# A change to a kernel

A Trainium2 kernel in raw Bass. Each change is traced through the code before it is run; then its result is given, and at the end why.

## The inputs

From the reference program:

~~~python
D_MODEL = 1024
BATCH = 1
SEQ = 128
DEPTH = 2
DEC_BATCH = 1
DEC_SEQ = 256
PAST_LEN = 128
GRID_W = 64
N_A_LAYERS = (DEPTH + 1) // 2
N_C_LAYERS = DEPTH // 2
MIX_W = D_MODEL
A_W = MIX_W // 2
HD_A = 64
H_A = A_W // HD_A
W_LORA = 64
A_LORA = 64
G_LORA = 128
A_COLS = 3 * A_W + 2 * W_LORA + 2 * A_LORA + G_LORA
B_W = MIX_W - A_W
H_B = 4
GD_B = B_W // H_B
CHUNK = 128
AB_COLS = A_COLS + 2 * B_W
CONV_W = 31
CONV_HALF = CONV_W // 2
N_KEYS = 128
N_EXPERTS = N_KEYS * N_KEYS
PEER_HEADS = 8
PEER_TOPK = 16
D_QUERY = 256
D_HALF = D_QUERY // 2
PEER_BLOCK = 128
EPS = 1e-6
LN_EPS = 1e-5
GN_EPS = 64e-5
kernel_name = 'hybrid_rwkv7_gmlp_conformer_peer_dit_step'
~~~

The reference program's inputs, by name, type and shape:

~~~text
x_prompt: float32 [1, 128, 1024]
x_sample: float32 [1, 256, 1024]
state_rwkv: float32 [1, 1, 2, 8, 64, 64]
c: float32 [1, 1024]
c_ctx: float32 [1024]
w_mod: float32 [2, 1024, 6144]
b_mod: float32 [2, 6144]
norm1: float32 [2, 1024]
norm2: float32 [2, 1024]
norm_f: float32 [1024]
w_in_ab: float32 [1, 1024, 2944]
mu_a: float32 [1, 1920]
w0: float32 [1, 2, 512]
w2: float32 [1, 2, 64, 512]
a0: float32 [1, 2, 512]
a2: float32 [1, 2, 64, 512]
g2: float32 [1, 128, 512]
k_k: float32 [1, 512]
k_a: float32 [1, 512]
r_k: float32 [1, 512]
lnx_g: float32 [1, 512]
lnx_b: float32 [1, 512]
lnv_g: float32 [1, 512]
lnv_b: float32 [1, 512]
w_s: float32 [1, 4, 128, 128]
b_s: float32 [1, 4, 128]
w_out_ab: float32 [1, 1024, 1024]
w_pw1: float32 [1, 1024, 2048]
b_pw1: float32 [1, 2048]
conv_k: float32 [1, 31, 1024]
conv_b: float32 [1, 1024]
lnc_g: float32 [1, 1024]
lnc_b: float32 [1, 1024]
w_pw2: float32 [1, 1024, 1024]
b_pw2: float32 [1, 1024]
w_query: float32 [2, 1024, 2048]
sub_keys: float32 [2, 2, 128, 128]
expert_u: float32 [2, 16384, 1024]
expert_v: float32 [2, 16384, 1024]
~~~

## The kernel

This version passes the check below. Parts that the changes do not touch are left out, as marked.

~~~python
from contextlib import ExitStack
import numpy as np
import concourse.bass as bass
from concourse import mybir
P = 128
D = 1024
DC = D // P
T_CTX, T_LAT = 128, 256
T = T_CTX + T_LAT
TB = T // P
GROUPS = ((0, T_CTX), (T_CTX, T))
A_W = 512
HEAD = 64
NP_ = A_W // P
A_CH = 15
IN_CH = 23
CHUNK = 64
NCH = T // CHUNK
TS = T + 1
LAT0 = T_CTX + 1
CONV_W, HALO = 31, 15
ROW = 64
NROW = T // ROW
# ... lines 24 to 30 stand in the diff
QT = 4
JQ = NK // QT
GRP = T // JQ
SEQ_TILES = 16 + NK * 2
# ... lines 35 to 56 left out
def offsets(entries):
# ... lines 58 to 60 left out
        at += n
# ... lines 62 to 70 stand in the diff
    _at += _n
# ... lines 72 to 77 stand in the diff
N_START = len(START)
# ... lines 79 to 85 left out
def val(i, a, b):
    return i * a + b
class Steps:
    def __init__(self, eng, sem):
        self.eng, self.sem, self.n = eng, sem, 0
    def mark(self, ins):
        self.n += 1
        ins.then_inc(self.sem, 1)
    def settle(self):
        self.eng.wait_ge(self.sem, self.n)
    def link(self, ins):
        self.mark(ins)
        self.settle()
# ... lines 99 to 133 left out
def build_trunk(nc, x_t, small_d, mixer_d, w_tiles, e_u, e_v, y_t, s_new, dbg=None):
    ctx = ExitStack()
    with ctx:
        def sb(name, cols, dt=F32):
            return ctx.enter_context(nc.sbuf_tensor(name, [P, cols], dt))
        def sem(name):
            return ctx.enter_context(nc.semaphore(name))
        x_sb = sb("x_sb", DC * T)
        x3 = x_sb[:, :].rearrange("p (c t) -> p c t", t=T)
        ring = sb("ring", RING * D)
# ... lines 144 to 150 left out
        with ExitStack() as mixers:
            h_sb = mixers.enter_context(nc.sbuf_tensor("h_sb", [P, DC * T + 4], F32))
            smallm = mixers.enter_context(nc.sbuf_tensor("smallm", [P, NMIXER], F32))
            arena = mixers.enter_context(nc.sbuf_tensor("arena", [P, ARENA], F32))
        h3 = h_sb[:, 0:DC * T].rearrange("p (c t) -> p c t", t=T)
        split = sb("split", SPLIT * 2 * D, F32R)
# ... lines 157 to 167 left out
        bank = [ctx.enter_context(nc.psum_tensor("bank%d" % i, [P, 512], F32)) for i in range(8)]
        def sm(name, a=0, b=None):
            buf, at = (small, SM) if name in SM else (smallm, MX)
            o, n = at[name]
            return buf[:, o + a:o + (n if b is None else b)]
# ... lines 173 to 177 left out
        s_x = sem("x_landed")
        s_small = sem("small_landed")
        w_land = [sem("w_landed%d" % i) for i in range(RING)]
        dense_used = sem("dense_tile_used")
        tile_used = sem("split_tile_used")
        hi_ready = sem("tile_rounded")
        lo_ready = sem("tile_rest_ready")
        s_mixer = sem("mixer_consts_landed")
        row_ready = sem("mod_rows_evacuated")
# ... lines 187 to 192 left out
        s_out = sem("stores_landed")
# ... lines 194 to 199 left out
        mod_added = sem("mod_bias_added")
        sq_ready = sem("squares_ready")
        ss_ready = sem("mean_square_ready")
        rt_ready = sem("root_ready")
# ... lines 204 to 221 left out
        st_in = sem("stat_inputs")
        st_mm = sem("stat_products")
        st_rt = sem("stat_roots")
        gm_t = sem("gmlp_transposed")
        gm_te = sem("gmlp_transposed_evac")
# ... lines 227 to 232 stand in the diff
        res_done = sem("residual_added")
        glu_g = sem("glu_gate_ready")
        glu_done = sem("glu_done")
        conv_tap = sem("conv_taps_added")
# ... lines 237 to 264 left out
        zs = ar(o, A_CH * TS).rearrange("p (c t) -> p c t", t=TS); o += A_CH * TS
        ZP = o
# ... lines 267 to 273 left out
        yb = h_sb[:, 1540:1540 + 4 * T].rearrange("p (c t) -> p c t", t=T)
# ... lines 275 to 284 left out
        at_, bt_, kt_, rt_ = (c4(take(1540)) for _ in range(4))
# ... lines 286 to 298 left out
        gy = at_
        gq = bt_
        gmean = kt_
        ya3 = ar(ZP + 1540, 4 * T)
        zc = ar(0, DC * NROW * ROWP).rearrange("p (c r t) -> p c r t", c=DC, t=ROWP)
        CO = DC * NROW * ROWP
        acc = ar(CO, DC * T).rearrange("p (c t) -> p c t", t=T)
        acq = ar(CO + 3072, DC * T).rearrange("p (c t) -> p c t", t=T)
        accs = ar(CO + 6144, DC * T).rearrange("p (c t) -> p c t", t=T)
# ... lines 308 to 336 left out
        both = take(4096)
# ... lines 338 to 357 left out
        def row(a, m):
            return a[:, m, :].rearrange("p (r t) -> p r t", t=ROW)
        block = ctx.enter_context(nc.Block())
        @block.sync
        def _(sp):
# ... lines 363 to 367 left out
            def load(n, src):
                m = n - RING
                if m < 0:
                    put(n, src, None, 0)
                elif m < N_DENSE0:
                    put(n, src, dense_used, dense(m))
                elif m < POS["pw1"]:
                    put(n, src, lo_ready, m - N_DENSE0 + 1)
                elif m < POS["peer1"]:
                    put(n, src, dense_used, dense(m))
                else:
                    put(n, src, lo_ready, SEQ_TILES + m - POS["peer1"] + 1)
            def experts(l, wq):
# ... lines 381 to 384 left out
                for first, uq, vq, _ in PHASES:
                    kinds = [(e_u, uq)] * (uq is not None) + [(e_v, vq)] * (vq is not None)
                    steps = 4 // len(kinds)
                    with sp.Fori(0, JQ // steps) as it:
                        for k in range(4):
                            src, q = kinds[k % len(kinds)]
                            j = val(it, steps, q * JQ + k // len(kinds))
# ... lines 392 to 403 stand in the diff
                             .rearrange("p (q i) -> p q i", i=HEAD)).then_inc(s_out, 16)
            experts(0, T_Q0)
            for n in range(POS["pw1"], POS["peer1"]):
                load(n, w_tiles[n - POS["pw1"] + T_PW1])
# ... lines 408 to 417 left out
        def _(pool):
            pool.memset(zp[:, :, 0:1], 0.0).then_inc(pool_init, 1)
            pool.memset(zp[:, :, T_CTX + 1:T_CTX + 2], 0.0).then_inc(pool_init, 1)
            pool.memset(zp[:, :, TS + 1:TS + 2], 0.0).then_inc(pool_init, 1)
            pool.memset(epsb[:, 0:1], EPS).then_inc(pool_init, 1)
# ... lines 423 to 440 stand in the diff
            for m in range(DC):
# ... lines 442 to 453 left out
        def _(act):
            st = Steps(act, a_step)
            norm_n = [0]
            def mod_evac(k):
                act.wait_ge(dense_used, dense(POS["mod%d" % k] + 7))
                if k >= 2:
# ... lines 460 to 467 stand in the diff
                sq3, h3, root = norm_bufs(which)[:3]
                for c in range(DC):
                    if ready is not None:
                        act.wait_ge(ready, count(c))
                    act.activation(sq3[:, c, :], x3[:, c, :], ACT.Square).then_inc(sq_ready, 1)
                act.wait_ge(ss_ready, u + 1)
# ... lines 474 to 479 stand in the diff
                            ins = act.activation(h3[:, c, a:b], sq3[:, c, a:b], ACT.Identity,
                                                 scale=scale5[:, l, which, c, g:g + 1],
# ... lines 482 to 489 stand in the diff
            act.wait_ge(s_small, 16)
            act.activation(silc[:, :], sm("cvec"), ACT.Silu).then_inc(silc_ready, 1)
# ... lines 492 to 498 stand in the diff
                ps = bank[m % 4]
                if m < A_CH:
                    st.mark(act.activation(zp[:, m, 1:1 + T_CTX], ps[:, 0:T_CTX], ACT.Copy))
                    act.activation(zp[:, m, 1 + LAT0:1 + TS], ps[:, T_CTX:T], ACT.Copy).then_inc(z_evac, 1)
                else:
                    dst = gu[:, m - 15, :] if m < 19 else gv[:, m - 19, :]
                    act.activation(dst, ps[:, 0:T], ACT.Copy).then_inc(z_evac, 1)
            for g in range(4):
                act.wait_ge(st_in, g + 1)
                act.activation(gs[:, g, :], gc[:, g, :], ACT.Square).then_inc(act_ready, 1)
# ... lines 509 to 514 stand in the diff
            act.wait_ge(zs_ready, A_CH)
            act.wait_ge(gm_ev, 4)
            act.activation(th, zs[:, 12, :], ACT.Tanh).then_inc(act_ready, 1)
# ... lines 518 to 524 stand in the diff
            for d in range(2):
# ... lines 526 to 537 left out
                act.activation(rt_, tmp3, ACT.Exp, scale=-DECAY).then_inc(ex_ready, 1)
# ... lines 539 to 545 stand in the diff
                    act.wait_ge(rw_mm, j + 1)
# ... lines 547 to 564 left out
                    else:
                        act.activation(dst, ps[:, :], ACT.Copy).then_inc(rw_evA, 1)
            act.wait_ge(st_in, 5)
            act.activation(gq, gy, ACT.Square).then_inc(act_ready, 1)
            for p in range(4):
# ... lines 570 to 587 stand in the diff
                    if kind == "q":
                        if j >= 2:
                            act.wait_ge(s_mm, 16 * l + j - 1)
                        act.activation(q_sb[:, j % 2, :], bank[j % 2][:, 0:T], ACT.Copy).then_inc(q_evac, 1)
# ... lines 592 to 672 left out
            for c in range(DC):
                act.wait_ge(st_in, 6 + c)
                act.activation(acq[:, c, :], accs[:, c, :], ACT.Square).then_inc(act_ready, 1)
            act.wait_ge(st_mm, 18)
            act.activation(lroot, bank[5][:, 0:T], ACT.Sqrt, bias=epsb[:, 1:2]).then_inc(st_rt, 1)
            for c in range(DC):
# ... lines 679 to 685 stand in the diff
                    act.wait_ge(res_done, DC + m - 1)
# ... lines 687 to 693 stand in the diff
        def _(pe):
            norm_n = [0]
            def landed(n):
                pe.wait_ge(w_land[n % RING], 16 * (n // RING + 1))
            def wt(n, c):
                o = (n % RING) * D + c * P
                return ring[:, o:o + P]
# ... lines 701 to 708 left out
            def linear(n, out, rhs, ready=None, before=0):
                landed(n)
                for c in range(DC):
                    if ready is not None:
                        pe.wait_ge(ready, before + c + 1)
                    mm = pe.matmul(out, wt(n, c), rhs[c], start=(c == 0), stop=(c == DC - 1))
# ... lines 715 to 719 left out
            sil = silc[:, :].rearrange("p (c g) -> p c g", g=2)
            def mod_rows(k):
                if k >= 2:
                    pe.wait_ge(row_ready, k - 1)
                for c in range(DC):
                    n = POS["mod%d" % k] + c
# ... lines 726 to 732 stand in the diff
                pe.wait_ge(row_ready, k + 1)
                if k >= 1:
                    pe.wait_ge(mod_added, k)
                for c in range(8):
                    o = MOD_COL + 2 * c
                    mm = pe.matmul(bank[7][:, o:o + 2], mrow[:, (k % 2) * D + c * P:(k % 2) * D + (c + 1) * P],
                                   sm("ident", 0, 2)[0:2], start=True, stop=True)
                mm.then_inc(row_mm, 1)
# ... lines 741 to 746 left out
            for m in range(IN_CH):
                if m >= 4:
# ... lines 749 to 760 stand in the diff
                    mm = pe.transpose(bank[g][:, b * P:(b + 1) * P], gc[:, g, b * P:(b + 1) * P], sm("ident"))
                mm.then_inc(gm_t, 1)
            for g in range(4):
                pe.wait_ge(gm_te, g + 1)
                for b in range(3):
                    out = bank[4 + g][:, b * P:(b + 1) * P]
                    pe.matmul(out, gtok[:, g * T + b * P:g * T + (b + 1) * P], sm("w_sT", g * P, (g + 1) * P),
                              start=True, stop=False)
# ... lines 769 to 782 stand in the diff
                q = slice(d * 64, d * 64 + 64)
# ... lines 784 to 788 left out
                for p in range(4):
                    pe.matmul(bank[p][:, 0:TS], sm("w2", p * P, (p + 1) * P)[q], th[q], start=True, stop=True)\
                      .then_inc(lw_mm, 1)
# ... lines 792 to 801 stand in the diff
                        continue
# ... lines 803 to 901 left out
            for p in range(4):
                pe.matmul(bank[p][:, 0:TS], sm("head_sum"), tmp0[:, p, :], start=True, stop=True).then_inc(kk_ss, 1)
            pe.wait_ge(st_rt, 8)
# ... lines 905 to 919 stand in the diff
                    o = (2 * ((E0 + e) % SPLIT) + x) * D
                    return split[:, o + a:o + b]
                def product(e, out, chunks):
                    for c in chunks:
                        for x, y in ((0, 0), (0, 1), (1, 0)):
                            mm = pe.matmul(out, part(e, x, c * P, (c + 1) * P), hp4[:, y, c, :],
# ... lines 926 to 1004 left out
                for c in range(DC):
                    if c >= 2:
                        pe.wait_ge(out_used, 16 * l + 2 * c - 2)
                    for b in range(3):
                        mm = pe.transpose(bank[6 + c % 2][:, b * P:(b + 1) * P], otok[:, b, c * P:(c + 1) * P],
# ... lines 1010 to 1013 left out
            def mean(c):
                pe.wait_ge(conv_done, c + 1)
                return pe.matmul(bank[4][:, 0:T], sm("mean_d"), acc[:, c, :], start=(c == 0), stop=(c == DC - 1))
            pe.wait_ge(out_used, 16)
            for m in range(8):
                for w in range(2):
                    if m >= 2:
# ... lines 1021 to 1046 stand in the diff
        def _(dve):
# ... lines 1048 to 1065 left out
            def mod_add(k):
                dve.wait_ge(row_mm, k + 1)
                o = MOD_COL
                dve.tensor_tensor(modv[:, 16 * k:16 * k + 16].rearrange("p (c g) -> p c g", g=2),
                                  bank[7][:, o:o + 16].rearrange("p (c g) -> p c g", g=2),
                                  sm("b_mod", 8 * k, 8 * k + 8).unsqueeze(2).to_broadcast([P, 8, 2]), ALU.add)\
                   .then_inc(mod_added, 1)
                dve.wait_ge(mod_added, k + 1)
                l, n = k // 6, k % 6 // 3
                if k % 3 == 1:
                    dve.scalar_tensor_tensor(
                        scale5[:, l, n], mod4[:, l, 24 * n + 8:24 * n + 16], 1.0,
                        sm("norm%d" % (n + 1), 8 * l, 8 * l + 8).unsqueeze(2).to_broadcast([P, 8, 2]),
                        ALU.add, ALU.mult).then_inc(mod_ready, 1)
            for k in range(6):
# ... lines 1081 to 1087 stand in the diff
                z = zp[:, m, 1:1 + TS]
                st.link(dve.tensor_tensor(t, zp[:, m, 0:TS], zp[:, m, 2:2 + TS], ALU.add))
                st.link(dve.scalar_tensor_tensor(t, t, 0.5, z, ALU.mult, ALU.subtract))
# ... lines 1091 to 1101 left out
            for g in range(4):
                dve.wait_ge(gm_mm, g + 1)
                dve.tensor_tensor(yb[:, g, :], gu[:, g, :], bank[4 + g][:, 0:T], ALU.mult).then_inc(gm_ev, 1)
            dve.wait_ge(zs_ready, A_CH)
            for p in range(4):
# ... lines 1107 to 1112 stand in the diff
            dve.scalar_tensor_tensor(nkk, nkk, -1.0, tmp1, ALU.mult, ALU.mult).then_inc(lw_sum, 1)
            dve.memset(ysum[:, :, T_CTX:LAT0], 0.0)
            for d in range(2):
                dve.wait_ge(lw_ev, 8 * d + 8)
                step = 1 if d == 0 else -1
                for p in range(4):
                    ins = dve.tensor_tensor_scan(tmp3[:, p, ::step], sm("keep", d * TS, (d + 1) * TS)[:, ::step],
# ... lines 1120 to 1141 left out
                st.mark(dve.tensor_copy(pC3[:, 2:6, :], rt_[:, :, LAT0 + off:TS:CHUNK].rearrange("p q c -> p c q")))
                st.mark(dve.tensor_tensor(bt_, bt_, kt_, ALU.mult))
                st.settle()
# ... lines 1145 to 1151 stand in the diff
                def band(lev):
                    o = (d * 6 + lev) * 64
                    return sm("bands", o, o + 64).unsqueeze(1).to_broadcast([P, 8, 64])
                for j, (dd, name, g, e) in enumerate(RW_JOBS):
# ... lines 1156 to 1200 left out
                    else:
                        s = g
                        n = len(SCAN[d][s])
                        for ci, (chain, c) in enumerate(SCAN[d][s]):
# ... lines 1205 to 1209 left out
                            else:
                                ins = dve.tensor_tensor(y, y, yp, ALU.add)
# ... lines 1212 to 1217 left out
            for p in range(4):
                ins = dve.tensor_scalar(tmp0[:, p, :], tmp0[:, p, :], sm("r_k", p, p + 1), None, ALU.mult)
            ins.then_inc(sc_ready, 1)
            for p in range(4):
                dve.wait_ge(st_mm, 8 + p + 1)
# ... lines 1223 to 1245 stand in the diff
                                                   x3[:, c, a:b], ALU.mult, ALU.add)
                    if done is not None:
                        ins.then_inc(done, 1)
                return ins
            for m in range(8):
                dve.wait_ge(dense_used, dense(POS["out"] + m))
# ... lines 1252 to 1258 stand in the diff
                st.settle()
                for r, v, i, t in zip(rows, vals, idxs, tmps):
                    st.mark(dve.max_index(i[:, 0:8], v[:, 0:8], r))
                    st.mark(dve.match_replace(t, v[:, 0:8], r, LOWEST))
                st.settle()
                for n, (v, t) in enumerate(zip(vals, tmps)):
                    ins = dve.max(v[:, 8:16], t)
# ... lines 1266 to 1274 left out
            def peer_dve(l):
# ... lines 1276 to 1325 left out
                for first, uq, vq, gq_ in PHASES:
# ... lines 1327 to 1347 left out
                    def coef_lo(i, s):
                        sl = s % 2
                        dve.wait_ge(chi, val(i, steps, V0 + vq * JQ + s + 1))
                        dve.tensor_tensor(cp4[:, sl, 1, :],
                                          buf4[:, vq % 2, bass.ds(val(i, steps, s), 1), :].rearrange("p o t -> p (o t)"),
                                          cp4[:, sl, 0, :].bitcast(F32), ALU.subtract).then_inc(clo, 1)
                    def body(i, last):
                        for s in range(steps):
# ... lines 1356 to 1360 left out
                            if gq_ is not None:
                                gb = 7 if (vq is not None) else (7, 4)[s % 2]
                                dve.wait_ge(tok_mm, val(i, steps, M0 + gq_ * JQ + s + 3))
                                dst = buf4[:, gq_ % 2, :, bass.ds(val(i, steps * GRP, s * GRP), GRP)]
                                dve.tensor_tensor(dst, bank[gb][:, 0:JQ * GRP].rearrange("p (t j) -> p j t", j=JQ),
# ... lines 1366 to 1377 stand in the diff
                for c in range(DC):
# ... lines 1379 to 1381 left out
            dve.wait_ge(out_used, 16)
# ... lines 1383 to 1395 stand in the diff
                dve.scalar_tensor_tensor(
# ... lines 1397 to 1410 stand in the diff
                dve.tensor_tensor(accs[:, c, :], acc[:, c, :], bank[4][:, 0:T], ALU.subtract).then_inc(st_in, 1)
            dve.wait_ge(st_in, 13)
            dve.wait_ge(st_rt, 9)
# ... lines 1414 to 1426 stand in the diff
def _constants():
# ... lines 1428 to 1457 left out
def _tiles(w):
    n = w.shape[1] // P
    return w.reshape(DC, P, n, P).transpose(2, 1, 0, 3).reshape(n, P, D)
def kernel(**inputs):
# ... lines 1462 to 1464 left out
    sm = _constants()
    cc = np.concatenate
# ... lines 1467 to 1474 left out
        sm[k] = _cols(a[k][0])
# ... lines 1476 to 1489 left out
    small, mixer = (np.ascontiguousarray(cc([sm[k] for k, _ in part], 1)) for part in (SMALL, MIXER))
# ... lines 1491 to 1498 stand in the diff
    arrays = {"x_t": x_t, "small": small, "mixer": mixer, "w_tiles": w, "e_u": e_u,
              "e_v": a["expert_v"].reshape(2, NK, NK, D)}
# ... lines 1501 to 1504 left out
    build_trunk(nc, ap["x_t"], ap["small"], ap["mixer"], ap["w_tiles"], ap["e_u"],
                ap["e_v"].rearrange("l i j d -> l j i d"), y_t, s_new)
# ... lines 1507 to 1510 left out
~~~

## The check

Each version is built for the chip and then run in the instruction-level simulator with its race detector on. The run must end, and the outputs must be finite and agree with the reference within bounds. A version can fail by a data race, a semaphore race, a deadlock, NaN or inf, wrong values, a read of memory that it has not written, or a refusal by the build. The simulator fills memory that was never written with NaN and refuses most reads of bytes that still belong to an earlier tile.

## Change 1, to the kernel above

~~~diff
--- before.py
+++ after.py
@@ -24,7 +24,7 @@
 ROWP = ROW + 2 * HALO
 DVE_TAPS = 19
 POOL_TAPS = CONV_W - DVE_TAPS
-TAP_STEP, TAP_ROUND = 4, 6
+TAP_STEP, TAP_ROUND = 4, 4
 HEADS, TOPK, NK = 8, 16, 128
 RING = 4
 SPLIT = 4
@@ -62,9 +62,9 @@
     return out, at
 SM, NSMALL = offsets(SMALL)
 MX, NMIXER = offsets(MIXER)
-STREAM = [("mod%d" % _k, DC) for _k in range(6)] + [("in", IN_CH), ("mod6", DC), ("mod7", DC), ("mod8", DC), ("out", 8),
-                                                ("mod9", DC), ("peer0", SEQ_TILES), ("pw1", 16), ("mod10", DC),
-                                                ("pw2", 8), ("mod11", DC), ("peer1", SEQ_TILES)]
+STREAM = [("mod%d" % _k, DC) for _k in range(6)] + [("in", IN_CH), ("mod6", DC), ("mod7", DC), ("mod8", DC),
+                                                ("mod9", DC), ("out", 8), ("mod10", DC), ("peer0", SEQ_TILES),
+                                                ("pw1", 16), ("mod11", DC), ("pw2", 8), ("peer1", SEQ_TILES)]
 POS, _at = {}, 0
 for _part, _n in STREAM:
     POS[_part] = _at
@@ -72,6 +72,9 @@
 N_DENSE0 = POS["peer0"]
 N_DENSE = POS["peer1"] - SEQ_TILES
 T_Q0, T_PW1, T_Q1 = N_DENSE0, N_DENSE0 + 16, N_DENSE + 16
+EARLY = (0, 2)
+def row_bank(k):
+    return 2 * (k % 2 if k < 10 else 11 - k)
 def dense(n):
     return n + 1 - (SEQ_TILES if n >= POS["pw1"] else 0)
 START = [("q", j) for j in range(16)] + [("u", j) for j in range(JQ)]
@@ -227,6 +230,7 @@
         gm_mm = sem("gmlp_mixed")
         gm_ev = sem("gmlp_mixed_evac")
         mix_ready = sem("mixer_input_ready")
+        bonus_read = sem("bonus_read")
         conv_act = sem("conv_activated")
         gm_norm = sem("gmlp_normed")
         out_used = sem("expert_out_added")
@@ -392,12 +396,17 @@
                             put(base + first + k, src[l, bass.ds(j, 1), :, :].rearrange("o i d -> (o i) d"),
                                 lo_ready, val(it, 4, E0 + first + k - RING + 1))
             sp.dma_start(small[:, :], small_d).then_inc(s_small, 16)
-            for n in range(24):
+            xd = x_t.rearrange("(c p) t -> p c t", p=P)
+            half = NMIXER // 2
+            for n in range(N_DENSE0):
                 load(n, w_tiles[n])
-            sp.dma_start(x3, x_t.rearrange("(c p) t -> p c t", p=P)).then_inc(s_x, 16)
-            sp.dma_start(smallm[:, :], mixer_d).then_inc(s_mixer, 16)
-            for n in range(24, N_DENSE0):
-                load(n, w_tiles[n])
+                if n in (16, 24):
+                    c = 0 if n == 16 else 4
+                    sp.dma_start(x3[:, c:c + 4], xd[:, c:c + 4]).then_inc(s_x, 16)
+                if n == 32:
+                    sp.dma_start(smallm[:, 0:half], mixer_d[:, 0:half]).then_inc(s_mixer, 16)
+                if n == 40:
+                    sp.dma_start(smallm[:, half:], mixer_d[:, half:]).then_inc(s_mixer, 16)
             sp.wait_ge(rw_evV, RW_EV[RW_AT[(1, "S", 1)]][1])
             for d in range(2):
                 sp.dma_start(s_new[d].rearrange("q p i -> p q i"), sm("s0", d * 256, (d + 1) * 256)
@@ -423,18 +432,24 @@
             pool.memset(epsb[:, 1:2], LN_EPS).then_inc(pool_init, 1)
             pool.memset(epsb[:, 2:3], GN_EPS).then_inc(pool_init, 1)
             def rests(l):
+                n0, e0 = POS["peer%d" % l], SEQ_TILES * l
+                def rest(k, i=0):
+                    r, p_ = (n0 + k) % RING, (e0 + k) % SPLIT
+                    pool.wait_ge(hi_ready, val(i, 4, e0 + k + 1))
+                    pool.tensor_tensor(split[:, (2 * p_ + 1) * D:(2 * p_ + 2) * D], ring[:, r * D:(r + 1) * D],
+                                       split[:, 2 * p_ * D:(2 * p_ + 1) * D].bitcast(F32), ALU.subtract)\
+                        .then_inc(lo_ready, 1)
+                for k in range(EARLY[l] // 2):
+                    rest(k)
                 for c in range(DC):
                     pool.wait_ge(hi_h, DC * l + c + 1)
                     pool.tensor_tensor(hp4[:, 1, c], ph[:, c], hp4[:, 0, c].bitcast(F32), ALU.subtract)\
                         .then_inc(lo_h, 1)
-                n0, e0 = POS["peer%d" % l], SEQ_TILES * l
-                with pool.Fori(0, SEQ_TILES // 4) as it:
-                    for k in range(4):
-                        r, p_ = (n0 + k) % RING, (e0 + k) % SPLIT
-                        pool.wait_ge(hi_ready, val(it, 4, e0 + k + 1))
-                        pool.tensor_tensor(split[:, (2 * p_ + 1) * D:(2 * p_ + 2) * D], ring[:, r * D:(r + 1) * D],
-                                           split[:, 2 * p_ * D:(2 * p_ + 1) * D].bitcast(F32), ALU.subtract)\
-                            .then_inc(lo_ready, 1)
+                for k in range(EARLY[l] // 2, 4):
+                    rest(k)
+                with pool.Fori(0, SEQ_TILES // 4 - 1) as it:
+                    for k in range(4, 8):
+                        rest(k, it)
             rests(0)
             pool.wait_ge(h_ready, 24)
             pool.memset(zc[:, :, :, :], 0.0).then_inc(pool_init, 1)
@@ -460,8 +475,16 @@
                     act.wait_ge(row_mm, k - 1)
                 for hf in range(2):
                     ins = act.activation(mrow[:, (k % 2) * D + hf * 512:(k % 2) * D + (hf + 1) * 512],
-                                         bank[2 * (k % 2) + hf][0:2, :], ACT.Copy)
+                                         bank[row_bank(k) + hf][0:2, :], ACT.Copy)
                 ins.then_inc(row_ready, 1)
+            def round_tile(l, e, it=None):
+                n = POS["peer%d" % l] + e
+                r, p_ = n % RING, (SEQ_TILES * l + e) % SPLIT
+                i = 0 if it is None else it
+                act.wait_ge(w_land[r], val(i, 16, 16 * (n // RING + 1)))
+                act.wait_ge(tile_used, val(i, 4, SEQ_TILES * l + e + 1))
+                act.activation(split[:, 2 * p_ * D:(2 * p_ + 1) * D], ring[:, r * D:(r + 1) * D], ACT.Copy)\
+                   .then_inc(hi_ready, 1)
             def norm_act(l, which, ready=None, count=None):
                 u = norm_n[0]
                 norm_n[0] += 1
@@ -474,6 +497,11 @@
                 act.activation(root, bank[0][:, 0:T], ACT.Sqrt, bias=epsb[:, 0:1]).then_inc(rt_ready, 1)
                 if which < 2:
                     act.wait_ge(mod_ready, 2 * l + which + 1)
+                    if which == 1 and l == 0:
+                        act.wait_ge(s_out, 32)
+                    if which == 1:
+                        for e in range(EARLY[l]):
+                            round_tile(l, e)
                     for c in range(DC):
                         act.wait_ge(xn_ready, DC * u + c + 1)
                         for g, (a, b) in enumerate(GROUPS):
@@ -482,8 +510,6 @@
                                                  bias=mod4[:, l, 24 * which + c, g:g + 1])
                         ins.then_inc(h_ready, 1)
                         if which == 1:
-                            if l == 0 and c == 0:
-                                act.wait_ge(s_out, 32)
                             act.wait_ge(h_ready, DC * (2 * l + 1) + c + 1)
                             act.activation(hp4[:, 0, c], ph[:, c], ACT.Copy).then_inc(hi_h, 1)
             act.sem_inc(gelu_done, 2)
@@ -492,7 +518,7 @@
             act.wait_ge(pool_init, 6)
             for k in range(6):
                 mod_evac(k)
-            act.wait_ge(s_x, 16)
+            act.wait_ge(s_x, 32)
             norm_act(0, 0)
             for m in range(IN_CH):
                 act.wait_ge(dense_used, dense(POS["in"] + m))
@@ -509,6 +535,7 @@
             for g in range(4):
                 act.wait_ge(st_mm, 4 + g + 1)
                 act.activation(gs[:, g, :], bank[4 + g][:, 0:T], ACT.Sqrt, bias=epsb[:, 1:2]).then_inc(st_rt, 1)
+            mod_evac(6)
             for g in range(4):
                 act.wait_ge(gm_t, g + 1)
                 act.activation(gtok[:, g * T:(g + 1) * T], bank[g][:, 0:T], ACT.Copy).then_inc(gm_te, 1)
@@ -518,7 +545,7 @@
             act.activation(sg, zs[:, 14, :], ACT.Sigmoid).then_inc(act_ready, 1)
             act.wait_ge(kk_sq, 1)
             act.activation(tmp2, nkk, ACT.Square).then_inc(act_ready, 1)
-            mod_evac(6)
+            mod_evac(7)
             for p in range(4):
                 act.wait_ge(kk_ss, p + 1)
                 act.activation(tmp1[:, p, :], bank[p][:, 0:TS], ACT.Sqrt).then_inc(kk_rt, 1)
@@ -539,7 +566,7 @@
                 act.activation(kt_, tmp3, ACT.Exp, scale=DECAY).then_inc(ex_ready, 1)
                 act.wait_ge(lw_sum, 2 * d + 3)
                 act.activation(at_, tmp1, ACT.Exp, scale=-DECAY).then_inc(ex_ready, 1)
-                mod_evac(7 + d)
+                mod_evac(8 + d)
                 for j, (dd, name, g, e) in enumerate(RW_JOBS):
                     if dd != d or e != "A":
                         continue
@@ -570,18 +597,10 @@
                 act.wait_ge(st_mm, 12 + p + 1)
                 act.activation(gmean[:, p, :], bank[4 + p][:, 0:TS], ACT.Sqrt, bias=epsb[:, 2:3]).then_inc(st_rt, 1)
             norm_act(0, 1, res_done, lambda c: c + 1)
-            mod_evac(9)
-            def round_tile(l, e, sem_count=None, it=None):
-                n = POS["peer%d" % l] + e
-                r, p_ = n % RING, (SEQ_TILES * l + e) % SPLIT
-                i = 0 if it is None else it
-                act.wait_ge(w_land[r], val(i, 16, 16 * (n // RING + 1)))
-                act.wait_ge(tile_used, val(i, 4, SEQ_TILES * l + e + 1))
-                act.activation(split[:, 2 * p_ * D:(2 * p_ + 1) * D], ring[:, r * D:(r + 1) * D], ACT.Copy)\
-                   .then_inc(hi_ready, 1)
+            mod_evac(10)
             def peer_act(l):
                 E0, U0, V0, M0 = SEQ_TILES * l, NK * l, NK * l, NK * l
-                for e in range(SPLIT):
+                for e in range(EARLY[l], SPLIT):
                     round_tile(l, e)
                 for e, (kind, j) in enumerate(START):
                     act.wait_ge(tile_used, E0 + e + 1 + SPLIT)
@@ -679,7 +698,7 @@
                 act.wait_ge(st_in, 14 + c)
                 act.activation(h3[:, c, :], accs[:, c, :], ACT.Silu, scale=sm("lnc_g", c, c + 1),
                                bias=sm("lnc_b", c, c + 1)).then_inc(conv_act, 1)
-            mod_evac(10)
+            mod_evac(11)
             for m in range(8):
                 act.wait_ge(dense_used, dense(POS["pw2"] + m))
                 if m >= 2:
@@ -687,7 +706,6 @@
                 act.activation(pw2t[:, m % 2, :], bank[m % 4][:, 0:T], ACT.Identity,
                                bias=sm("b_pw2", m, m + 1)).then_inc(pw2_ev, 1)
             norm_act(1, 1, res_done, lambda c: DC + c + 1)
-            mod_evac(11)
             peer_act(1)
             norm_act(0, 2, out_used, lambda c: 16 + 2 * c + 2)
         @block.tensor
@@ -726,7 +744,7 @@
                     landed(n)
                     for hf in range(2):
                         o = (n % RING) * D + hf * 512
-                        mm = pe.matmul(bank[2 * (k % 2) + hf][0:2, :], sil[:, c, :], ring[:, o:o + 512],
+                        mm = pe.matmul(bank[row_bank(k) + hf][0:2, :], sil[:, c, :], ring[:, o:o + 512],
                                        start=(c == 0), stop=(c == DC - 1))
                     mm.then_inc(dense_used, 1)
             def mod_turn(k):
@@ -749,12 +767,15 @@
                     pe.wait_ge(z_evac, m - 3)
                 linear(POS["in"] + m, bank[m % 4][:, 0:T], hs, h_ready if m == 0 else None, 0)
             pe.wait_ge(z_evac, IN_CH)
-            pe.wait_ge(s_mixer, 16)
+            pe.wait_ge(s_mixer, 32)
             for g in range(4):
                 pe.matmul(bank[g][:, 0:T], sm("mean_p"), gv[:, g, :], start=True, stop=True).then_inc(st_mm, 1)
             for g in range(4):
                 pe.wait_ge(act_ready, g + 1)
                 pe.matmul(bank[4 + g][:, 0:T], sm("mean_p"), gs[:, g, :], start=True, stop=True).then_inc(st_mm, 1)
+            pe.wait_ge(st_in, 4)
+            mod_rows(6)
+            pe.wait_ge(row_ready, 7)
             for g in range(4):
                 pe.wait_ge(gm_norm, g + 1)
                 for b in range(3):
@@ -769,14 +790,15 @@
                     mm = pe.matmul(out, sm("ones")[0:1], sm("b_s", g * P, (g + 1) * P)[0:1], start=False,
                                    stop=True)
                 mm.then_inc(gm_mm, 1)
-            mod_rows(6)
+            mod_rows(7)
             pe.wait_ge(act_ready, 7)
             pe.wait_ge(gm_ev, 4)
-            pe.wait_ge(row_ready, 7)
+            pe.wait_ge(row_ready, 8)
             for p in range(4):
                 pe.matmul(bank[p][:, 0:TS], sm("head_sum"), tmp2[:, p, :], start=True, stop=True).then_inc(kk_ss, 1)
             mod_turn(6)
-            pe.wait_ge(mod_added, 7)
+            mod_turn(7)
+            pe.wait_ge(mod_added, 8)
             def H(hp):
                 return slice(hp * 64, hp * 64 + 64)
             for d in range(2):
@@ -792,10 +814,10 @@
                     pe.matmul(bank[4 + p][:, 0:TS], sm("a2", p * P, (p + 1) * P)[q], zs[q, 13, :], start=True,
                               stop=True).then_inc(lw_mm, 1)
                 pe.wait_ge(lw_ev, 8 * d + 8)
-                mod_rows(7 + d)
-                mod_turn(7 + d)
+                mod_rows(8 + d)
+                mod_turn(8 + d)
                 pe.wait_ge(sc_ready, d + 1)
-                pe.wait_ge(mod_added, 8 + d)
+                pe.wait_ge(mod_added, 9 + d)
                 eye = sm("eye64")
                 for j, (dd, name, g, e) in enumerate(RW_JOBS):
                     if dd != d:
@@ -905,15 +927,27 @@
             for p in range(4):
                 pe.matmul(bank[4 + p][:, 0:TS], sm("g2", p * P, (p + 1) * P), sg, start=True, stop=True)\
                   .then_inc(kk_ss, 1)
-            pe.wait_ge(mix_ready, 1)
+            pe.wait_ge(bonus_read, 4)
+            for m in range(RING):
+                n = POS["out"] + m
+                landed(n)
+                for c in range(4, DC):
+                    pe.matmul(bank[m][:, 0:T], wt(n, c), yb[:, c - 4, :], start=(c == 4), stop=False)
+            for m in range(RING):
+                for c in range(4):
+                    if m == 0:
+                        pe.wait_ge(mix_ready, c + 1)
+                    mm = pe.matmul(bank[m][:, 0:T], wt(POS["out"] + m, c), ya3[:, c * T:(c + 1) * T], start=False,
+                                   stop=(c == 3))
+                mm.then_inc(dense_used, 1)
             ys = [ya3[:, c * T:(c + 1) * T] for c in range(4)] + [yb[:, c, :] for c in range(4)]
-            for m in range(8):
+            for m in range(RING, 8):
                 linear(POS["out"] + m, bank[m][:, 0:T], ys)
             norm_pe(1)
             pe.wait_ge(res_done, 8)
-            mod_rows(9)
-            mod_turn(9)
-            pe.wait_ge(mod_added, 10)
+            mod_rows(10)
+            mod_turn(10)
+            pe.wait_ge(mod_added, 11)
             def peer_pe(l):
                 E0, U0, V0, M0 = SEQ_TILES * l, NK * l, NK * l, NK * l
                 def part(e, x, a, b):
@@ -1021,26 +1055,24 @@
                         pe.wait_ge(glu_done, m - 1)
                     linear(POS["pw1"] + 2 * m + w, bank[2 * (m % 2) + w][:, 0:T], hs,
                            h_ready if m == w == 0 else None, 2 * DC)
-                if m >= 2:
-                    mean(m - 2)
-            mean(6)
-            mean(7).then_inc(st_mm, 1)
+                if m >= 3:
+                    mean(m - 3)
+            for c in range(DC - 3, DC):
+                mm = mean(c)
+            mm.then_inc(st_mm, 1)
             for c in range(DC):
                 pe.wait_ge(act_ready, 9 + c)
                 mm = pe.matmul(bank[5][:, 0:T], sm("mean_d"), acq[:, c, :], start=(c == 0), stop=(c == DC - 1))
             mm.then_inc(st_mm, 1)
-            mod_rows(10)
+            mod_rows(11)
             pe.wait_ge(conv_act, 8)
-            mod_turn(10)
+            mod_turn(11)
             for m in range(8):
                 if m >= 4:
                     pe.wait_ge(pw2_ev, m - 3)
                 linear(POS["pw2"] + m, bank[m % 4][:, 0:T], hs)
             norm_pe(1)
             pe.wait_ge(res_done, 16)
-            mod_rows(11)
-            mod_turn(11)
-            pe.wait_ge(mod_added, 12)
             peer_pe(1)
             norm_pe(2)
         @block.vector
@@ -1081,7 +1113,7 @@
                 mod_add(k)
             norm_dve()
             dve.wait_ge(pool_init, 3)
-            dve.wait_ge(s_mixer, 16)
+            dve.wait_ge(s_mixer, 32)
             for m in range(A_CH):
                 dve.wait_ge(z_evac, m + 1)
                 t = zshift[:, m % 2, :]
@@ -1107,6 +1139,7 @@
                 ins = dve.tensor_scalar(nkk[:, p, :], zs[:, 4 + p, :], sm("k_k", p, p + 1), None, ALU.mult)
             ins.then_inc(kk_sq, 1)
             mod_add(6)
+            mod_add(7)
             dve.wait_ge(kk_rt, 4)
             st.link(dve.tensor_scalar(tmp1, tmp1, 1e-12, None, ALU.max))
             st.link(dve.reciprocal(tmp1, tmp1))
@@ -1145,7 +1178,7 @@
                 dve.tensor_tensor(rt_, rt_, zs[:, 0:4, :], ALU.mult)
                 dve.tensor_tensor(kt_, kt_, tmp2, ALU.mult)
                 dve.tensor_tensor(at_, at_, nkk, ALU.mult).then_inc(sc_ready, 1)
-                mod_add(7 + d)
+                mod_add(8 + d)
                 strict = sm("strict", 64 * d, 64 * d + 64).unsqueeze(1).to_broadcast([P, 8, 64])
                 incl = sm("incl", 64 * d, 64 * d + 64).unsqueeze(1).to_broadcast([P, 8, 64])
                 eye = sm("eye64").unsqueeze(1).to_broadcast([P, 8, 64])
@@ -1223,23 +1256,23 @@
                 ins = dve.tensor_tensor(gy[:, p, :], ysum[:, p, :], bank[p][:, 0:TS], ALU.subtract)
             ins.then_inc(st_in, 1)
             dve.wait_ge(st_in, 5)
-            dve.wait_ge(st_rt, 8)
-            st.link(dve.reciprocal(gmean, gmean))
-            st.link(dve.tensor_tensor(gy, gy, gmean, ALU.mult))
-            for p in range(4):
-                st.mark(dve.tensor_scalar(gy[:, p, :], gy[:, p, :], sm("lnx_g", p, p + 1), sm("lnx_b", p, p + 1),
-                                          ALU.mult, ALU.add))
             for p in range(4):
                 dve.wait_ge(kk_ss, 4 + p + 1)
-                st.mark(dve.tensor_tensor(rt_[:, p, :], zs[:, 8 + p, :], bank[p][:, 0:TS], ALU.mult))
-            st.settle()
-            st.link(dve.tensor_tensor(gy, gy, rt_, ALU.add))
+                dve.tensor_tensor(rt_[:, p, :], zs[:, 8 + p, :], bank[p][:, 0:TS], ALU.mult).then_inc(bonus_read, 1)
             for p in range(4):
+                dve.wait_ge(st_rt, 4 + p + 1)
+                st.link(dve.reciprocal(gmean[:, p, :], gmean[:, p, :]))
+                st.link(dve.tensor_tensor(gy[:, p, :], gy[:, p, :], gmean[:, p, :], ALU.mult))
+                st.link(dve.tensor_scalar(gy[:, p, :], gy[:, p, :], sm("lnx_g", p, p + 1), sm("lnx_b", p, p + 1),
+                                          ALU.mult, ALU.add))
+                st.link(dve.tensor_tensor(gy[:, p, :], gy[:, p, :], rt_[:, p, :], ALU.add))
                 dve.wait_ge(kk_ss, 8 + p + 1)
                 for t0, c0, n in SEG:
                     ins = dve.tensor_tensor(ya3[:, p * T + t0:p * T + t0 + n], gy[:, p, c0:c0 + n],
                                             bank[4 + p][:, c0:c0 + n], ALU.mult)
-            ins.then_inc(mix_ready, 1)
+                    if t0 == 0:
+                        st.mark(ins)
+                ins.then_inc(mix_ready, 1)
             def residual(l, gate, c, src, done):
                 for g, (a, b) in enumerate(GROUPS):
                     ins = dve.scalar_tensor_tensor(x3[:, c, a:b], src[:, a:b], mod4[:, l, gate + c, g:g + 1],
@@ -1252,7 +1285,7 @@
                 residual(0, 16, m, bank[m], None).then_inc(res_done, 1)
             dve.wait_ge(res_done, 8)
             norm_dve(1)
-            mod_add(9)
+            mod_add(10)
             def top16(rows, vals, idxs, tmps, free=None):
                 for r, v in zip(rows, vals):
                     st.mark(dve.max(v[:, 0:8], r))
@@ -1366,12 +1399,12 @@
                                                   dst, ALU.mult).then_inc(mult_done, 1)
                                 if not end:
                                     gated_cols(i, s + 1)
+                    if vq is not None:
+                        coef_lo(0, 0)
                     if gq_ is not None:
                         dve.wait_ge(gelu_done, U0 + (gq_ + 1) * JQ + 2)
                         hots(0, 0)
                         gated_cols(0, 0)
-                    if vq is not None:
-                        coef_lo(0, 0)
                     with dve.Fori(0, n - 1) as it:
                         body(it, False)
                     body(n - 1, True)
@@ -1383,13 +1416,15 @@
             norm_dve()
             dve.wait_ge(pool_init, 7)
             def conv(m, i, t):
-                dve.wait_ge(conv_tap, val(i, TAP_ROUND, m * DVE_TAPS + t))
-                dve.scalar_tensor_tensor(row(acc, m), zc[:, m, :, bass.ds(val(i, TAP_ROUND, t), ROW)],
+                out = row((acc, accs)[t % 2], m)
+                dve.wait_ge(conv_tap, val(i, TAP_ROUND, m * DVE_TAPS + t - 1))
+                dve.scalar_tensor_tensor(out, zc[:, m, :, bass.ds(val(i, TAP_ROUND, t), ROW)],
                                          small[:, bass.ds(val(i, DC * TAP_ROUND, SM["conv_k"][0] + DC * t + m), 1)],
-                                         row(acc, m), ALU.mult, ALU.add).then_inc(conv_tap, 1)
+                                         out, ALU.mult, ALU.add).then_inc(conv_tap, 1)
             def conv_join(m):
                 dve.wait_ge(pool_tap, 4 * (m + 1))
-                dve.wait_ge(conv_tap, DVE_TAPS * (m + 1))
+                dve.wait_ge(conv_tap, DVE_TAPS * min(m + 2, DC))
+                st.link(dve.tensor_tensor(acc[:, m, :], acc[:, m, :], accs[:, m, :], ALU.add))
                 dve.tensor_tensor(acc[:, m, :], acc[:, m, :], acq[:, m, :], ALU.add).then_inc(conv_done, 1)
             for m in range(DC):
                 dve.wait_ge(glu_g, m + 1)
@@ -1397,14 +1432,17 @@
                     zc[:, m, :, HALO:HALO + ROW], bank[2 * (m % 2)][:, 0:T].rearrange("p (r t) -> p r t", t=ROW),
                     sm("b_pw1", m, m + 1), glug[:, m % 2, :].rearrange("p (r t) -> p r t", t=ROW),
                     ALU.add, ALU.mult).then_inc(glu_done, 1)
-                if m >= 1:
-                    conv_join(m - 1)
                 dve.wait_ge(halo_done, 2 * m + 2)
                 dve.tensor_scalar(row(acc, m), zc[:, m, :, 0:ROW], sm("conv_k", m, m + 1), sm("conv_b", m, m + 1),
                                   ALU.mult, ALU.add).then_inc(conv_tap, 1)
-                with dve.Fori(0, (DVE_TAPS - 1) // TAP_ROUND) as it:
+                dve.tensor_scalar(row(accs, m), zc[:, m, :, 1:1 + ROW], sm("conv_k", DC + m, DC + m + 1), None,
+                                  ALU.mult).then_inc(conv_tap, 1)
+                conv(m, 0, 2)
+                with dve.Fori(0, (DVE_TAPS - 3) // TAP_ROUND) as it:
                     for t in range(TAP_ROUND):
-                        conv(m, it, 1 + t)
+                        conv(m, it, 3 + t)
+                if m >= 1:
+                    conv_join(m - 1)
             conv_join(DC - 1)
             dve.wait_ge(st_mm, 17)
             for c in range(DC):
@@ -1414,13 +1452,12 @@
             st.link(dve.reciprocal(lrstd, lroot))
             for c in range(DC):
                 dve.tensor_tensor(accs[:, c, :], accs[:, c, :], lrstd, ALU.mult).then_inc(st_in, 1)
-            mod_add(10)
+            mod_add(11)
             for m in range(8):
                 dve.wait_ge(pw2_ev, m + 1)
                 residual(1, 16, m, pw2t[:, m % 2, :], None).then_inc(res_done, 1)
             dve.wait_ge(res_done, 16)
             norm_dve(1)
-            mod_add(11)
             peer_dve(1)
             dve.wait_ge(out_used, 32)
             norm_dve(2)
@@ -1491,8 +1528,8 @@
     pw1 = _tiles(a["w_pw1"][0])
     pw1 = pw1.reshape(2, 8, P, D).transpose(1, 0, 2, 3).reshape(16, P, D)
     mod = [a["w_mod"][l].reshape(DC, P, 6, D).transpose(2, 0, 1, 3).reshape(48, P, D) for l in range(2)]
-    w = cc([mod[0], _tiles(a["w_in_ab"][0]), mod[1][0:24], _tiles(a["w_out_ab"][0]), mod[1][24:32],
-            _tiles(a["w_query"][0]), pw1, mod[1][32:40], _tiles(a["w_pw2"][0]), mod[1][40:48],
+    w = cc([mod[0], _tiles(a["w_in_ab"][0]), mod[1][0:32], _tiles(a["w_out_ab"][0]), mod[1][32:40],
+            _tiles(a["w_query"][0]), pw1, mod[1][40:48], _tiles(a["w_pw2"][0]),
             _tiles(a["w_query"][1])], 0)
     e_u = np.ascontiguousarray(a["expert_u"].reshape(2, NK, NK, DC, P).transpose(0, 2, 4, 3, 1)).reshape(2, NK, P, D)
     x_t = np.ascontiguousarray(cc([a["x_prompt"][0], a["x_sample"][0]], 0).T)
~~~

### Trace

1. Hunks in order.
- `TAP_ROUND` 6 to 4.
- `STREAM`: mod9 before "out", mod10 before "peer0", mod11 before "pw2".
- `EARLY = (0, 2)`; `row_bank(k)`; new semaphore `bonus_read`.
- SP: `x3` in two DMAs on `s_x`, `smallm` in two on `s_mixer`.
- Pool: `rests` peeled into `rest(k)`.
- ACT: `mod_evac` bank; `round_tile` moved and called early; `s_out` wait hoisted; `s_x` 32; `mod_evac(6..11)` each one stage earlier.
- PE: `mod_rows` bank; `s_mixer` 32; `mod_rows(6..11)` earlier; out projection split over banks 0-3; `mean` lag 3.
- DVE: `s_mixer` 32; `mod_add` renumbered; per-p group norm, `bonus_read`, `mix_ready` four times; `coef_lo` reordered; conv on `acc` and `accs`.
- Host: tile order of `w`.

2. Stream. mod0-5 occupy 0..47, in 48..70, mod6-9 71..102, out 103..110, mod10 111..118; `N_DENSE0` = 119. The host list gives 48+23+32+8+8 = 119, then 16 query, 16 pw1, 8 mod11, 8 pw2, 16 query. PE consumes in, 6, 7, 8, 9, out, 10, peer0, pw1, 11, pw2, peer1. The orders agree.

3. Split DMAs. Two DMAs share `s_x` and two share `s_mixer`; the printed waits ask for 32, the full count. The Trainium skill, "DMA: Bandwidth & Descriptors", warns that partial counts on a shared semaphore are unsafe. The DMAs are issued at n = 16..40, and loads up to 47 need only `mod_rows`, so there is no cycle.

4. `mod_rows(6)` writes banks 0,1 (`row_bank(6)` = 0). The earlier readers are the DVE `gc` subtractions, closed by `pe.wait_ge(st_in, 4)`. The transposes follow `pe.wait_ge(row_ready, 7)`. `mod_evac(6)` waits `row_mm` 5, already met, and its `mrow` half 0 was last read by `mod_turn(4)`.

5. `mod_rows(7)` writes banks 2,3 after the gmlp loop, which waited `gm_te` 4 for ACT's reads of banks 0-3. The head sums follow `row_ready` 8. `mod_evac(7)` needs `row_mm` 6, met by `mod_turn(5)`, and `act_ready` 7 is raised before it. `mod_turn(6)` writes bank 7 after `gm_ev` 4. `mod_turn(7)` waits `mod_added` 7; DVE runs `mod_add(6)` and `mod_add(7)` before `kk_rt`. ACT's `kk_rt` work does not depend on them. No cycle forms.

6. `mod_rows(8+d)` uses banks 0,1 then 2,3, after `lw_ev` 8d+8, which covers the readers of the four `w2` banks. `mod_evac(8)` needs `row_mm` 7 and `mod_evac(9)` needs 8; both turns come earlier on PE. `mod_added` 9+d matches `mod_add(8+d)`.

7. `mod_rows(10)`: `row_bank` = 2, banks 2,3, after `res_done` 8. Bank 0, which ACT reads for the root, is left alone. `mod_ready` 2 comes from k = 4; `mod_evac(10)` follows the norm.

8. `mod_rows(11)`: `row_bank` = 0, banks 0,1. Were the GLU readers done? The `mean` matmuls waited `conv_done` 8, which DVE raises after all GLU products, each behind `glu_g`. `mod_turn(11)` waits `row_ready` 12 before pw2 rewrites bank 0. `mod_ready` 4 comes from k = 10, now earlier. The layer-1 gate `residual(1, 16, ...)` is k = 8, done long before.

9. The removed `pe.wait_ge(mod_added, 12)`. Does `peer_pe(1)` touch bank 7 while `mod_add(11)` reads it? DVE runs `mod_add(11)` with its own `wait_ge(mod_added, 12)` before the residuals, and PE waits `res_done` 16. Covered.

10. Out projection. Banks 0-3 are rewritten after `bonus_read` 4; the earlier `gy` subtractions completed at `st_in` 5. Each bank holds one group: `start` at c = 4, `stop` at c = 3 of the second pass, so no written-bits are cleared across groups. Tiles 103..106 sit in slots 3,0,1,2; their loads need `dense_used` up to 103, met by `mod_rows(9)`. `dense_used` then counts 104..107 in order. Banks 4-7 are rewritten after `mix_ready` 4. For p < 3 `mix_ready` hangs on the second segment only; the Trainium skill, "PSUM — Partial Sum Buffer", states the VectorE queue is strict FIFO, and the former code also marked only the last instruction.

11. `rt_` written, then read by the add. The write increments `bonus_read`; DVE never waits on `bonus_read`, and the old `st.settle()` on those writes is gone. Between them stand three `st.link` calls, each waiting for completion of a later DVE instruction. In-order completion on DVE puts the `rt_` writes before the read, the same principle as `ins.then_inc` on the last of a loop. `st_rt` 5..8 matches the four roots. This closes provided a later instruction's completion covers earlier ones.

12. `ya3` aliasing. `ya3` lies at `ZP + 1540`; for p = 0 it is written while `gy`, `gmean` of later p are still live. Those come from `take(1540)`; their base offsets are left out. ACT's last root (`st_rt` 8) may now run after the first `ya3` write, which matters only if `gmean` overlaps. `gq` was consumed by the matmuls before `kk_ss` 9.

13. Conv counts. Taps per m: 0, 1, `conv(m,0,2)`, then 4 trips of 4: t = 3..18, total 19. Tap parity: i·4+t keeps the parity of t, so odd taps go to `accs`, even to `acc`. For m = 0: tap 2 waits 1 (tap 0 done), tap 3 waits 2 (tap 1), tap 18 waits 17 (tap 16 gives count 17). For m = 7, tap 2 waits 134, tap 0's count. Each wait covers the previous writer of the same buffer. `conv_join(0)` after m = 1 waits 38, issued; `conv_join(6)` and `conv_join(7)` wait 152 = 19·8.

14. `accs` early use. `accs` lies at `CO + 6144`, disjoint from `acc` and `acq`; tap 1 writes it before any read. The later subtraction into `accs` follows `st_mm` 17. Other arena tenants at that moment are left out; the write comes after `h_ready` 24 and `pool_init` 7.

15. `mean` lag. `mean(0)` is issued after m = 3's linears, and needs `conv_join(0)`, after DVE's m = 1. PE at m = 3 waits `glu_done` 2. `mean(4)` after m = 7; the tail runs 5, 6, 7. DVE's m needs linears m, issued before `mean(m-3)`. No cycle.

16. Early rounding, l = 1. e = 0,1 wait `w_land` for tiles peer1+0,1, whose loads need pw2 tiles consumed, earlier on PE. `tile_used` SEQ_TILES+e+1 uses the unchanged formula; `peer_act` waits `E0+e+1+SPLIT`, implying an offset of SPLIT already met after peer0. Pool runs `rest(0)`, the `lo_h` loop, `rest(1..3)`, then k = 4..7 over SEQ_TILES/4−1 trips: 4 + 268 = 272. For l = 0 nothing is early. `split` is a separate allocation from `ring`.

17. `coef_lo(0, 0)` now precedes the `gelu_done` wait. It waits `chi` from ACT; a cycle would need `chi` to depend on `hots` or `gated_cols`, and those ACT lines are left out. It reads `buf4[:, vq % 2]`, finished by DVE's multiplies in an earlier phase.

18. Weighing. No certain fault appears in the printed lines; counts, banks and stream positions agree. The riskiest access is the read of `rt_[:, p, :]`, closed only by the intervening `st.link` waits, with the aliasing of step 12 and the reorder of step 17 resting on unprinted lines. The forecast is a pass.

Verdict before the run: it passes the check (chance of passing: 62 in 100).

### Result

The version passed the check.

## Why change 1 passed

A near version failed with a data race:

~~~text
PsumBankConflict: PSUM bank conflict (core 0): Activation READ(bank0) and the earlier PE WRITE(bank0) both use PSUM bank 0, partitions 0-31, and nothing orders them: the earlier instruction is PE instruction #3423 and engine Activation is only synchronized with PE instructions through #3416.
Prior Instruction I-8340 :  PE Matmult wait:S[w_landed2]>=464 out=[dt.float32@bank0_set:[[512, 2], [1, 512]]] in=[dt.float32@ring_set+2048:[[4096, 128], [1, 512]], dt.float32@silc_set+6:[[16, 128], [1, 2]]] start_tensor_calc=False stop_tensor_calc=False tile_size=(128, 32) tile_position=(0, 0) 
[cut]
~~~

From that version to this one (the hunks that bear on the fault; 12 others are left out):

~~~diff
--- before.py
+++ after.py
@@ -73,4 +73,7 @@
 N_DENSE = POS["peer1"] - SEQ_TILES
 T_Q0, T_PW1, T_Q1 = N_DENSE0, N_DENSE0 + 16, N_DENSE + 16
+EARLY = (0, 2)
+def row_bank(k):
+    return 2 * (k % 2 if k < 10 else 11 - k)
 def dense(n):
     return n + 1 - (SEQ_TILES if n >= POS["pw1"] else 0)
@@ -466,6 +476,14 @@
                 for hf in range(2):
                     ins = act.activation(mrow[:, (k % 2) * D + hf * 512:(k % 2) * D + (hf + 1) * 512],
-                                         bank[2 * (k % 2) + hf][0:2, :], ACT.Copy)
+                                         bank[row_bank(k) + hf][0:2, :], ACT.Copy)
                 ins.then_inc(row_ready, 1)
+            def round_tile(l, e, it=None):
+                n = POS["peer%d" % l] + e
+                r, p_ = n % RING, (SEQ_TILES * l + e) % SPLIT
+                i = 0 if it is None else it
+                act.wait_ge(w_land[r], val(i, 16, 16 * (n // RING + 1)))
+                act.wait_ge(tile_used, val(i, 4, SEQ_TILES * l + e + 1))
+                act.activation(split[:, 2 * p_ * D:(2 * p_ + 1) * D], ring[:, r * D:(r + 1) * D], ACT.Copy)\
+                   .then_inc(hi_ready, 1)
             def norm_act(l, which, ready=None, count=None):
                 u = norm_n[0]
@@ -732,5 +745,5 @@
                     for hf in range(2):
                         o = (n % RING) * D + hf * 512
-                        mm = pe.matmul(bank[2 * (k % 2) + hf][0:2, :], sil[:, c, :], ring[:, o:o + 512],
+                        mm = pe.matmul(bank[row_bank(k) + hf][0:2, :], sil[:, c, :], ring[:, o:o + 512],
                                        start=(c == 0), stop=(c == DC - 1))
                     mm.then_inc(dense_used, 1)
~~~

The tightest place is `mod_rows(10)`, which now follows `norm_pe(1)` with only `pe.wait_ge(res_done, 8)` before it. ACT then reads `bank[0][:, 0:T]` for the `Sqrt` root behind `ss_ready`, and no printed PE wait covers that read. `row_bank` keeps the two apart: `11 - k` gives 1 for k = 10, so the rows go to banks 2 and 3. The original kernel ran `mod_rows(9)` here, and its odd parity gave the same banks.

The near version kept `bank[2 * (k % 2) + hf]`, which is bank 0 for k = 10. In the message, `w_landed2>=464` is 16·29, so the tile is 114 in slot 2. That is c = 3 of mod10 (111..118), matching `silc_set+6` and `ring_set+2048`. It is the seventh matmul of `mod_rows(10)`, and #3423 − #3416 = 7, so ACT was likely synchronized only through the norm's last matmul. The message is cut before the reader, which is likely the root `Sqrt`.

The rule stands in the message and in the Trainium skill, "PSUM — Partial Sum Buffer": two engines on one bank and quadrant need a semaphore or another order between them; if both are there at the same time, the chip raises `PSUM_COLLISION`. A chip run of either version: not run.

The trace in hindsight. Step 7 decided it: `row_bank(10)` = 2 leaves bank 0 to ACT's root read, the likely reader in the near version's failure. Step 12 is false in one claim: ACT's last root cannot run after the first `ya3` write, because that write waits for `kk_ss` 9, which PE raises only after `pe.wait_ge(st_rt, 8)`. Step 18 ranked the `rt_` read as riskiest, while the only failing run points at step 7's bank choice.

Steps 4 (the `gc` subtractions), 6 (`lw_ev` covering the `w2` readers), 10 (`SEG`), 12, 14, 16 (the `tile_used` offset, inferred) and 17 rested on left-out lines. The pass settles, for the simulator only, the completion order assumed in steps 10 and 11, the `ya3` aliasing of step 12 and the `coef_lo` reorder of step 17.

To carry over. When a stage whose PSUM bank comes from an index parity such as `k % 2` is moved or renumbered, recompute the bank at its new position. Check it against every bank another engine may still be reading there, and find the wait that orders each such pair.
